# A change to a kernel

A Trainium2 kernel in raw Bass. Each change is traced through the code before it is run; then its result is given, and at the end why.

## The inputs

From the reference program:

~~~python
D_MODEL = 1024
BATCH = 1
SEQ = 256
DEPTH = 2
DEC_BATCH = 1
DEC_SEQ = 256
PAST_LEN = 128
N_MIXERS = 2
N_A_LAYERS = (DEPTH + 1) // 2
N_B_LAYERS = DEPTH // 2
N_HEADS = 4
HEAD_DIM = D_MODEL // N_HEADS
CHUNK = 128
N_GATE_COLS = 4 * N_HEADS
M_INIT = -1e30
HEAD_NORM_EPS = 1e-6
CONV_W = 3
N_EXPERTS = 16
N_GROUPS = 4
EXPERTS_PER_GROUP = N_EXPERTS // N_GROUPS
TOP_K = 2
D_EXPERT = 256
LN_EPS = 1e-5
ALPHA = (2.0 * DEPTH) ** 0.25
BETA = (8.0 * DEPTH) ** -0.25
kernel_name = "hybrid_mlstm_shortconv_grouped_moe_encoder"
F32 = jnp.float32
_drawn_inputs = setup_inputs
def setup_inputs(seed: int = 0) -> dict:
    key = jax.random.key(seed)
    ks = jax.random.split(key, 20)
    d = D_MODEL
    i_bias = _normal(ks[5], (N_A_LAYERS, 2, N_HEADS), 0.1)
    f_bias = jnp.linspace(3.0, 6.0, N_HEADS, dtype=F32)[None, None, :] + _normal(ks[6], (N_A_LAYERS, 2, N_HEADS), 0.1)
    b_gate = jnp.stack([i_bias, f_bias], axis=2).reshape(N_A_LAYERS, N_GATE_COLS)
    return {
        "x_prompt": _normal(ks[0], (BATCH, SEQ, d), 1.0),
        "x_sample": _normal(ks[1], (DEC_BATCH, DEC_SEQ, d), 1.0),
        "router_w": _normal(ks[2], (d, N_EXPERTS), d ** -0.5),
        "router_b": _normal(ks[3], (N_EXPERTS,), 0.01),
        "mlstm_w_in": _normal(ks[4], (N_A_LAYERS, d, 4 * d + N_GATE_COLS), d ** -0.5),
        "mlstm_b_gate": b_gate,
        "mlstm_norm_g": 1.0 + _normal(ks[7], (N_A_LAYERS, d), 0.02),
        "mlstm_w_out": _normal(ks[8], (N_A_LAYERS, d, d), BETA * d ** -0.5),
        "conv_w_in": _normal(ks[9], (N_B_LAYERS, d, 3 * d), d ** -0.5),
        "conv_w": _normal(ks[10], (N_B_LAYERS, CONV_W, d), CONV_W ** -0.5),
        "conv_w_out": _normal(ks[11], (N_B_LAYERS, d, d), BETA * d ** -0.5),
        "ln1_g": 1.0 + _normal(ks[12], (DEPTH, d), 0.02),
        "ln1_b": _normal(ks[13], (DEPTH, d), 0.02),
        "moe_w_gu": _normal(ks[14], (DEPTH, N_EXPERTS, d, 2 * D_EXPERT), d ** -0.5),
        "moe_w_down": _normal(ks[15], (DEPTH, N_EXPERTS, D_EXPERT, d), BETA * D_EXPERT ** -0.5),
        "ln2_g": 1.0 + _normal(ks[16], (DEPTH, d), 0.02),
        "ln2_b": _normal(ks[17], (DEPTH, d), 0.02),
    }
def setup_inputs(seed=0):
    import zlib
    import numpy as np
    out = dict(_drawn_inputs(seed))
    spreads = {}
    factors = {}
    for name, (base, spread) in spreads.items():
        noise = np.random.default_rng([zlib.crc32(name.encode()), seed]).standard_normal(out[name].shape)
        drawn = base * np.exp(spread * noise) if base else spread * noise
        out[name] = __import__('jax').numpy.asarray(drawn.astype(out[name].dtype))
    for name, factor in factors.items():
        out[name] = (out[name] * factor).astype(out[name].dtype)
    return out
~~~

## The kernel

This version passes the check below. Parts that the changes do not touch are left out, as marked.

~~~python
from contextlib import ExitStack
import concourse.bass as bass
from concourse import mybir
ALU = mybir.AluOpType
ACT = mybir.ActivationFunctionType
AX = mybir.AxisListType
F32 = mybir.dt.float32
F32R = mybir.dt.float32r
I32 = mybir.dt.int32
U32 = mybir.dt.uint32
P = 128
NO_ROW = 2048.0
NEG = -1e30
class Steps:
    def __init__(self, engine, sem):
        self.engine, self.sem, self.n, self.turn = engine, sem, 0, 0
# ... lines 17 to 19 left out
    def wait(self, but=0):
        self.engine.wait_ge(self.sem, self.turn + self.n - but)
    def loop(self, turn, per_turn):
        self.turn, self.before, self.per_turn = turn * per_turn, self.n, per_turn
    def end(self, turns):
        assert self.n - self.before == self.per_turn, (self.n - self.before, self.per_turn)
        self.turn, self.n = 0, self.before + turns * self.per_turn
def trunk(nc, x_prompt, x_sample, router_w, router_b, mlstm_w_in, mlstm_b_gate, mlstm_norm_g, mlstm_w_out,
          conv_w_in, conv_w, conv_w_out, ln1_g, ln1_b, moe_w_gu, moe_w_down, ln2_g, ln2_b,
          y_prompt, y_sample, PLACES=P):
    S = x_prompt.shape[1]
    D = x_prompt.shape[2]
    T = 2 * S
    NT = T // P
    KC = D // P
    E = moe_w_gu.shape[1]
# ... lines 36 to 43 left out
    UNIT = 2048
    CG = 512
# ... lines 46 to 48 left out
    SPLIT_CONV = MIX1_UNITS + 2 * E
    HL_CREDIT = 2
    BANK_CREDIT = 8
    RING1, RINGM, RING2 = 4, 12, 6
    phases = [(RING1, MIX1_UNITS), (RINGM, MOE_UNITS), (RING2, MIX2_UNITS), (RINGM, MOE_UNITS)]
    before = []
# ... lines 55 to 60 left out
    with ctx:
        def sb(name, shape, dt=F32):
            return ctx.enter_context(nc.sbuf_tensor(name, shape, dt))
        def sem(name):
            return ctx.enter_context(nc.semaphore(name))
# ... lines 66 to 70 left out
        ln_g = sb("ln_g", [P, D])
        ln_b = sb("ln_b", [P, D])
        temp = sb("temp", [P, 3072])
        ident = sb("ident", [P, P])
        pick_head = sb("pick_head", [NH, NH, P])
        mask_fw, mask_bw = ln_b[:, 0:S], ln_b[:, S:2 * S]
        earlier = sb("earlier", [P, P], F32R)
# ... lines 78 to 91 left out
        taps = sb("taps", [P, 3, KC])
# ... lines 93 to 96 left out
        stats = sb("stats", [P, NT, 2, 6])
        mean_var = sb("mean_var", [P, NT, 2])
# ... lines 99 to 121 left out
        ps = ctx.enter_context(nc.psum_tensor("ps", [P, 8, 512], F32))
        x_dram = [nc.dram_tensor(f"x_of_experts_{n}", (T, D), F32, kind="Internal").ap() for n in range(2)]
        y_dram = [nc.dram_tensor(f"expert_out_{n}", (2 * T, D), F32, kind="Internal").ap() for n in range(2)]
        def raw(slot):
            return arena[:, slot * UNIT:(slot + 1) * UNIT]
# ... lines 127 to 161 left out
            temp[:, 2816 + 16 * n:2832 + 16 * n] for n in range(8))
        r_tops = temp[:, 2944:3072].rearrange("p (k n) -> p k n", k=2)
        r_gated = temp[:, 2752:2784].rearrange("p (k n) -> p k n", k=2)
        r_rank = temp[:, 2560:2688].rearrange("p (k n) -> p k n", k=2)
# ... lines 166 to 172 stand in the diff
        u_T = words(7 * UNIT, 2048).rearrange("p (c t) -> p c t", c=4)
        conv_T = words(8 * UNIT, 2048).rearrange("p (c t) -> p c t", c=4)
        g_T = words(9 * UNIT, 4096).rearrange("p (c t) -> p c t", c=KC)
        late_xT = words(3 * UNIT, 1024).rearrange("p (c s) -> p c s", c=KC)
# ... lines 177 to 184 left out
        s_hl = sem("unit_multiplied")
        s_bank = sem("bank_summed")
        s_free = sem("bank_evacuated")
        s_tr = sem("tile_half_transposed")
        s_xth = sem("xt_hi_ready")
        s_xtl = sem("xt_lo_ready")
# ... lines 191 to 225 left out
        s_xr = sem("x_tile_ready")
        s_xr3 = sem("x_last_tile_ready")
        s_st_x = sem("x_stored")
        s_out = sem("output_stored")
# ... lines 230 to 235 stand in the diff
        s_rexp = sem("router_exps_ready")
        s_chosen = sem("experts_chosen")
        s_rank = sem("places_multiplied")
# ... lines 239 to 252 left out
        s_ht = sem("hidden_transposed_read")
        s_dn = sem("down_multiplied")
        s_ye = sem("expert_result_read")
# ... lines 256 to 262 stand in the diff
        s_glx = sem("g_lo_ready")
        s_dve = sem("vector_steps")
        s_pool = sem("gpsimd_steps")
# ... lines 266 to 269 left out
        def raw_count(phase, u, turn=0):
            ring = phases[phase][0]
            return (turn + (before[phase][u % ring] + u // ring + 1)) * 16
        def wait_bank(eng, group, unit, c):
            if c < 3:
                eng.wait_ge(s_bank, group * 3 + (c + 1))
            else:
                eng.wait_ge(s_hl, unit + (HL_CREDIT + 1))
        def wait_x(eng, call, t):
            if t < NT - 1:
                eng.wait_ge(s_xr, (NT - 1) * call + t + 1)
            else:
                eng.wait_ge(s_xr3, call + 1)
        block = ctx.enter_context(nc.Block())
        @block.sync
        def _(sp):
# ... lines 286 to 288 left out
            def load(slot, src, k):
                sp.dma_start(raw(slot).rearrange("p (k n) -> p k n", k=k), src).then_inc(s_raw[slot], 16)
            w_in, w_out, cw_in, cw_out = mlstm_w_in[0], mlstm_w_out[0], conv_w_in[0], conv_w_out[0]
            for t in range(NT):
                sp.dma_start(x_in[:, t, :], x_tiles[t]).then_inc(s_x[t], 16)
                if t == 0:
                    sp.dma_start(gate_w[:, :, :], w_in[:, 4 * D:4 * D + 16].rearrange("(k p) n -> p k n", p=P)
                                 ).then_inc(s_par, 16)
                    sp.dma_start(gate_b[:, :], mlstm_b_gate.rearrange("o n -> n o")).then_inc(s_par, 16)
            u = 0
            for half in range(2):
                for part in range(4):
                    for kh in range(2):
                        if u >= RING1:
                            sp.wait_ge(s_lo, u - RING1 + 1)
                        load(u % RING1, rows4(w_in, 4 * kh, part * D + half * CG), 4)
                        u += 1
            for half in range(2):
                for kh in range(2):
                    sp.wait_ge(s_lo, u - RING1 + 1)
# ... lines 309 to 316 left out
            def expert_loads(layer, turn, first):
# ... lines 318 to 321 left out
                for j, k in (in_turn if first else later):
                    e = turn * 4 + j
                    u = 3 * j + k
                    if first and u in (9, 10):
                        if u == 9:
                            stores(2 * layer, tiles(x_dram[layer]), zn, s_st_x)
                            sp.wait_ge(s_st_x, 64 * (layer + 1))
                            sp.wait_ge(s_gat[0], 16 * (E // 2) * layer + 16)
                    elif first and layer == 0:
                        if u < RING1:
                            sp.wait_ge(s_lo, MIX1_UNITS - RING1 + 1 + u)
                        else:
                            sp.wait_ge(s_tr, 16)
                    elif first:
                        if u < RING2:
                            last = max(v for v in range(MIX2_UNITS) if v % RING2 == u)
                            sp.wait_ge(s_lo, SPLIT_CONV + last + 1)
                        else:
                            sp.wait_ge(s_glx, KC)
                    elif k < 2:
                        sp.wait_ge(s_lo, turn * 8 + (split_phase - 8 + 2 * j + k + 1))
                    else:
                        sp.wait_ge(s_dn, turn * 4 + (16 * layer - 4 + j + 1))
# ... lines 345 to 349 left out
            def late_loads(layer):
                L = late[layer]
                sp.wait_ge(s_routed, 1 + layer)
                n = sp.value_load(most[0:1, 0:1], min_val=0, max_val=T)
                with sp.If(n > PLACES):
                    sp.wait_ge(s_lo, SPLIT0[layer] + 2 * E)
                    sp.wait_ge(s_dn, 16 * layer + E)
                    for r in range(1, ROUNDS):
                        with sp.Fori(0, E) as e:
                            sp.wait_ge(L["free"], e + ((r - 1) * E + 1))
# ... lines 360 to 364 left out
                            sp.dma_start(raw(2).rearrange("p (k n) -> p k n", k=2),
                                         dn.rearrange("(k p) n -> p k n", p=P)).then_inc(L["w"], 16)
                    sp.wait_ge(L["free"], E * (ROUNDS - 1) + 1)
                    sp.wait_ge(L["sca"], 16 * E * (ROUNDS - 1))
            def come_back(layer):
                sp.wait_ge(s_st_x, 64 * (layer + 1))
                sp.wait_ge(s_lo, SPLIT0[layer] + 2 * E)
                sp.dma_start(x_back, x_dram[layer].rearrange("(t p) d -> p t d", p=P)).then_inc(s_xb, 16)
# ... lines 373 to 380 stand in the diff
            late_loads(0)
            order = [(cw_in, part * D + half * CG) for half in range(2) for part in (1, 2, 0)]
            order += [(cw_out, half * CG) for half in range(2)]
            def conv_load(u):
                w, c0 = order[u // 2]
                load(u % RING2, rows4(w, 4 * (u % 2), c0), 4)
            for u in range(RING2):
                if u % 3 < 2:
                    sp.wait_ge(s_lo, SPLIT0[0] + 2 * (12 + u // 3) + u % 3 + 1)
                else:
                    sp.wait_ge(s_dn, 12 + u // 3 + 1)
                conv_load(u)
            come_back(0)
            for u in range(RING2, MIX2_UNITS):
                sp.wait_ge(s_lo, SPLIT_CONV + u - RING2 + 1)
# ... lines 396 to 402 left out
            sp.wait_ge(s_out, 64)
        @block.tensor
        def _(pe):
# ... lines 406 to 409 left out
            def transpose_halves(stage, source, ready):
                for t in range(NT):
                    ready(t)
                    if stage == 0 and t == 2:
                        pe.wait_ge(s_nrow, 32)
                        pe.transpose(ps[:, 7, 0:4 * KC], norm_rows, ident[0:4 * KC, 0:4 * KC]).then_inc(s_nct, 1)
                    if stage == 0 and t == 3:
                        pe.wait_ge(s_ncol, 1)
                    for half in range(2):
                        if stage == 1 and half == 1:
                            pe.wait_ge(s_hb, 8)
                        for c in range(4):
                            f0 = (4 * half + c) * P
# ... lines 423 to 425 left out
            def unit_features(s, kh, bank0, before_bank, count):
                for c in range(4):
                    before_bank(c)
                    for k in range(4):
                        w = slice(k * CG + c * P, k * CG + (c + 1) * P)
                        x = 4 * kh + k
                        ins = products(ps[:, bank0 + c, :],
                                       [(w_hi[:, s, w], xt_hi[:, x, :]), (w_hi[:, s, w], xt_lo[:, x, :]),
                                        (w_lo[:, s, w], xt_hi[:, x, :])],
                                       kh == 0 and k == 0, kh == 1 and k == 3)
                    if c == 3:
                        ins.then_inc(s_hl, 1)
                    elif count:
                        ins.then_inc(s_bank, 1)
            def unit_tokens(s, kh, bank0, before_bank, count):
                for t in range(NT):
# ... lines 442 to 450 left out
                    if t == 3:
                        ins.then_inc(s_hl, 1)
                    elif count:
# ... lines 454 to 458 left out
                                    (w_l[:, k, :], xt_hi[:, k, tok])], k == 0, k == KC - 1)
                return ins
            def spin(n, bank):
# ... lines 462 to 467 stand in the diff
            transpose_halves(0, x_in, lambda t: pe.wait_ge(s_x[t], 16))
            pe.wait_ge(s_small, 2)
            pe.wait_ge(s_xtl, 8)
            small_times(gate_w_hi, gate_w_lo, slice(0, T)).then_inc(s_gmm, 1)
            pe.wait_ge(s_gb, 1)
            for kind in range(4):
                ins = pe.matmul(ps[0:NH, 4 + kind, :], ident[0:16, kind * NH:(kind + 1) * NH], gates_T,
# ... lines 475 to 484 left out
            with pe.Fori(0, 2) as half:
                for g in range(4):
                    for kh in range(2):
# ... lines 488 to 492 left out
                        else:
                            wait = nothing
                        (unit_features if g < 2 else unit_tokens)(kh, kh, 4 * (g % 2), wait, kh == 1)
# ... lines 496 to 548 left out
            def out_projection(layer, first_unit, first_bank, chunks_ready=0):
# ... lines 550 to 562 left out
                def raw_T(t, half):
                    pe.wait_ge(s_sum, 2 * NT * layer + (t + 1 if half == 0 else NT + t + 1))
                    for c in range(4):
                        f0 = (4 * half + c) * P
# ... lines 567 to 706 left out
            def late_experts(layer):
# ... lines 708 to 710 left out
                with pe.If(n > PLACES):
                    pe.wait_ge(s_ye, E * layer + E)
                    pe.nop().then_inc(L["free"], 1)
                    for r in range(1, ROUNDS):
# ... lines 715 to 720 left out
                        with pe.Fori(0, E) as e:
# ... lines 722 to 740 left out
                            for half in range(2):
                                for k in range(2):
                                    ins = pe.matmul(ps[:, 5 + half, :], h_T[:, 0, k, :],
                                                    raw(2)[:, k * D + half * CG:k * D + (half + 1) * CG],
# ... lines 745 to 747 left out
                            pe.nop().then_inc(L["free"], 1)
            router(0)
            experts(0)
# ... lines 751 to 762 stand in the diff
                tok = slice(b * S, (b + 1) * S)
                for c in chunks:
                    for k in range(4):
                        w = slice(k * CG + c * P, k * CG + (c + 1) * P)
# ... lines 767 to 771 left out
                    if b == 1 and c == 3:
                        ins.then_inc(s_hl, 1)
                    elif b == 1 and kh == 1:
# ... lines 775 to 786 stand in the diff
            conv_T(2)
            pe.wait_ge(s_lo, SPLIT_CONV + 2)
            request_features(1, 0, range(2))
            conv_T(3)
            request_features(1, 0, range(2, 4))
            pe.wait_ge(s_xtl, 24)
            request_features(0, 1, range(4))
            request_features(1, 1, range(4))
            for half in range(2):
                for g in range(3):
                    for kh in range(2):
                        if half == 0 and g == 0:
# ... lines 799 to 813 stand in the diff
                act.wait_ge(s_raw[slot], loaded)
                act.wait_ge(s_hl, n + 1)
                act.activation(w_hi[:, parity, :], raw(slot), ACT.Copy).then_inc(s_hi, 1)
            def halves_hi(stage, tiles=range(NT)):
# ... lines 818 to 824 stand in the diff
            def root(call, t):
                act.wait_ge(s_stat, NT * call + t + 1)
                act.activation(std[:, t:t + 1], mean_var[:, t, 1:2], ACT.Sqrt, bias=eps_ln[:, :]).then_inc(s_std, 1)
# ... lines 828 to 849 left out
            act.activation(gate_w_hi[:, :, :], gate_w[:, :, :], ACT.Copy).then_inc(s_act, 1)
# ... lines 851 to 856 left out
            with act.Fori(0, 2) as half:
                for g in range(4):
# ... lines 859 to 861 left out
                    for c in range(4):
                        wait_bank(act, half * 4 + g, half * 8 + (2 * g + 1), c)
                        bank = ps[:, 4 * (g % 2) + c, :]
                        if g == 0:
                            dst = qT[:, bass.ds(half * 4 + c, 1), :].rearrange("p o t -> p (o t)")
                            act.activation(dst, bank, ACT.Copy).then_inc(s_free, 1)
                        elif g == 1:
                            dst = kT[:, bass.ds(half * 4 + c, 1), :].rearrange("p o t -> p (o t)")
                            act.activation(dst, bank, ACT.Copy, scale=HD ** -0.5).then_inc(s_free, 1)
                        elif g == 2:
                            act.activation(v_ext[:, c, bass.ds(half * 2, 2), 0:HD],
                                           bank.rearrange("p (h d) -> p h d", h=2), ACT.Copy).then_inc(s_free, 1)
# ... lines 874 to 903 left out
            def experts(layer):
# ... lines 905 to 917 left out
                def result_read(e, j):
# ... lines 919 to 923 left out
                    act.activation(ye[:, j % 2, :], ps[:, 5:7, :].rearrange("p b n -> p (b n)"), ACT.Copy,
                                   scale=gate_slot[:, e:e + 1]).then_inc(s_ye, 1)
# ... lines 926 to 945 left out
            def late_experts(layer):
# ... lines 947 to 949 left out
                with act.If(n > PLACES):
                    act.wait_ge(s_sca[0], 16 * (E // 2) * (layer + 1))
                    for r in range(1, ROUNDS):
                        with act.Fori(0, E) as e:
                            n = e + ((r - 1) * E + 1)
                            act.wait_ge(L["tr"], n)
                            act.activation(late_xT.rearrange("p c s -> p (c s)"),
                                           ps[:, 0:2, :].rearrange("p b n -> p (b n)"), ACT.Copy).then_inc(L["xt"], 1)
# ... lines 958 to 960 left out
                            act.activation(h_T[:, 0].rearrange("p k s -> p (k s)"), ps[:, 4, 0:2 * P], ACT.Copy
                                           ).then_inc(L["ht"], 1)
                            act.wait_ge(L["dn"], n)
                            act.activation(ye[:, 0, :], ps[:, 5:7, :].rearrange("p b n -> p (b n)"), ACT.Copy,
                                           scale=gate_cur[:, 0:1]).then_inc(L["ye"], 1)
                            act.wait_ge(L["sca"], n * 16)
            def scale_residual(call):
                act.wait_ge(s_xb, 16 * (call // 2 + 1))
                for t in range(NT):
# ... lines 970 to 1000 stand in the diff
            late_experts(1)
            scale_residual(3)
            for t in range(NT):
                root(3, t)
        @block.vector
        def _(dve):
            step_done = Steps(dve, s_dve)
            def do(ins):
                step_done(ins)
                step_done.wait()
            def unit_lo(n, slot, parity):
                dve.wait_ge(s_hi, n + 1)
                dve.tensor_tensor(w_lo[:, parity, :], raw(slot), w_hi[:, parity, :].bitcast(F32), ALU.subtract
                                  ).then_inc(s_lo, 1)
            def half_lo(stage, t):
# ... lines 1016 to 1030 stand in the diff
                def scale_and_shift(t):
                    dve.wait_ge(s_std, 4 * call + t + 1)
# ... lines 1033 to 1040 stand in the diff
                stat(0)
# ... lines 1042 to 1051 stand in the diff
                if call == 1:
                    half_lo(3, 2)
                    half_lo(3, 3)
            dve.engine_nop().then_inc(s_hl, HL_CREDIT)
            dve.engine_nop().then_inc(s_free, BANK_CREDIT)
            dve.engine_nop().then_inc(s_hev, 4)
# ... lines 1058 to 1071 left out
            dve.tensor_scalar(gates_T, ps[0:16, 0, :], gate_b[:, :], None, ALU.add).then_inc(s_gb, 1)
# ... lines 1073 to 1089 left out
            dve.tensor_tensor(rout_const[:, :, :], spread[:, 2:4, :],
                              rout_b[:, :].unsqueeze(1).to_broadcast([P, 2, E]), ALU.add).then_inc(s_rc, 1)
# ... lines 1092 to 1199 left out
            def mixer_norm(layer, group, unit, slots):
                call = 2 * layer
                def summed(t, half):
                    wait_bank(dve, group + half, unit + 2 * half + 1, t)
# ... lines 1204 to 1206 left out
                    dve.scalar_tensor_tensor(out=part, in0=part, scalar=ALPHA, in1=ps[:, 4 * half + t, :],
                                             op0=ALU.mult, op1=ALU.add).then_inc(s_sum, 1)
                    dve.wait_ge(s_sum, 2 * NT * layer + NT * half + t + 1)
                    step_done(dve.bn_stats(stats[:, t, half, :], part))
                def centred(t):
# ... lines 1212 to 1214 left out
                    if t == 0:
                        dve.wait_ge(s_lnp, 16 + 32 * (call + 1))
                    dve.wait_ge(s_stat, NT * call + t + 1)
                    step_done(dve.scalar_tensor_tensor(out=zn[:, t, :], in0=z[:, t, :], scalar=mean_var[:, t, 0:1],
                                                       in1=ln_g[:, :], op0=ALU.subtract, op1=ALU.mult))
                    dve.wait_ge(s_std, NT * call + t + 1)
# ... lines 1221 to 1237 left out
                do(dve.tensor_tensor(per_token(r_log), ps[:, 0:NT, 0:E], wide(rstd[:, :], E), ALU.mult))
                do(dve.tensor_tensor(per_token(r_log), per_token(r_log),
                                     rout_const[:, layer, :].unsqueeze(1).to_broadcast([P, NT, E]), ALU.add))
                do(dve.tensor_reduce(r_one[:, :], per_token(r_log), AX.X, ALU.max))
# ... lines 1242 to 1253 stand in the diff
                in_order = group_first[:, :].unsqueeze(1).to_broadcast([P, NT * NG, GE])
                dve.wait_ge(s_rexp, layer + 1)
                g = groups(r_prob)
                step_done(dve.tensor_tensor(r_big, g[:, :, 0:2], g[:, :, 2:4], ALU.max))
# ... lines 1258 to 1382 left out
            def late_experts(layer):
# ... lines 1384 to 1386 left out
                with dve.If(n > PLACES):
                    dve.wait_ge(s_ye, E * layer + E)
                    dve.wait_ge(s_sca[0], 16 * (E // 2) * (layer + 1))
                    dve.wait_ge(s_sca[1], 16 * (E // 2) * (layer + 1))
                    for r in range(1, ROUNDS):
# ... lines 1392 to 1396 left out
                        dve.tensor_scalar(rows_of[:, :, :], ps[:, 7, 0:2 * E].rearrange("p (e c) -> p e c", c=2),
                                          NO_ROW, None, ALU.add).then_inc(L["tab"], 1)
                        dve.tensor_reduce(gate_slot[:, :], ps[:, 7, 2 * E:4 * E].rearrange("p (e c) -> p e c", c=2),
                                          AX.X, ALU.add).then_inc(L["tab"], 1)
                        dve.wait_ge(L["tab"], 2 * r)
                        with dve.Fori(0, E) as e:
                            n = e + ((r - 1) * E + 1)
                            dve.tensor_copy(gate_cur[:, :], gate_slot[:, bass.ds(e, 1)])
                            dve.tensor_copy(rows_cur[:, :, :], rows_of[:, bass.ds(e, 1), :]).then_inc(L["ix"], 1)
                            dve.wait_ge(L["silu"], n)
                            dve.tensor_tensor(h_tok[:, 0, :], ps[:, 2, FE:2 * FE], silu_g[:, 0, :], ALU.mult
# ... lines 1408 to 1412 left out
            late_experts(0)
            dve.wait_ge(s_cwt, 1)
            dve.tensor_copy(taps[:, :, :].rearrange("p w c -> p (w c)"), ps[:, 0, 0:3 * KC]).then_inc(s_taps, 1)
# ... lines 1416 to 1463 stand in the diff
            last_token, last_result = pool.to_reg(T - 1), pool.to_reg(2 * T - 1)
            x_tiles = [x_prompt[0, 0:P, :], x_prompt[0, P:S, :], x_sample[0, 0:P, :], x_sample[0, P:S, :]]
            def spread(row):
                return row.rearrange("(o n) -> o n", o=1).to_broadcast([P, D])
            done(pool.memset(ident[:, :], 0.0))
            done.wait()
            pool.affine_select(out=ident[:, :], in_=ident[:, :], compare_op=ALU.not_equal, fill=1.0, base=0,
# ... lines 1471 to 1477 left out
            pool.dma_start(ln_g[:, :], spread(mlstm_norm_g[0])).then_inc(s_lnp, 16)
# ... lines 1479 to 1510 left out
            pool.engine_nop().then_inc(s_const, 1)
# ... lines 1512 to 1524 left out
            def experts(layer):
                source, target = x_dram[layer], y_dram[layer]
# ... lines 1527 to 1536 left out
                def scatter(e, j):
                    pool.wait_ge(s_ye, e + (c0 + 1))
# ... lines 1539 to 1543 left out
                pool.engine_nop().then_inc(s_gi, 1)
# ... lines 1545 to 1560 left out
                with pool.If(n > PLACES):
                    for r in range(1, ROUNDS):
                        with pool.Fori(0, E) as e:
# ... lines 1564 to 1566 left out
                            pool.indirect_dma_start(out=xg[:, 0, :], out_offset=None, in_=source,
                                                    in_offset=bass.IndirectOffsetOnAxis(rows_cur[:, 0, 0:1], 0),
                                                    bounds_check=limit, oob_is_err=False).then_inc(L["gat"], 16)
                            pool.wait_ge(L["ye"], n)
                            pool.reg_add(limit, one_less[1], 1)
                            pool.indirect_dma_start(out=target,
                                                    out_offset=bass.IndirectOffsetOnAxis(rows_cur[:, 0, 1:2], 0),
# ... lines 1574 to 1584 stand in the diff
            for t in range(NT):
# ... lines 1586 to 1597 stand in the diff
def kernel(**inputs):
    import numpy as np
    import concourse.bacc as bacc
    from concourse.bass_utils import run_bass_kernel_spmd
# ... lines 1602 to 1613 left out
~~~

## The check

Each version is built for the chip and then run in the instruction-level simulator with its race detector on. The run must end, and the outputs must be finite and agree with the reference within bounds. A version can fail by a data race, a semaphore race, a deadlock, NaN or inf, wrong values, a read of memory that it has not written, or a refusal by the build. The simulator fills memory that was never written with NaN and refuses most reads of bytes that still belong to an earlier tile. The race detector takes semaphore waits and drains, with what follows from them, as order. Queue order serves between TensorE's matmuls and transposes, except in the row-tile case below; on another engine it does not order a compute instruction's write after an earlier compute instruction's read, whatever the distance. It also counts as data races, when nothing orders them, two engines on one PSUM bank and 32-partition quadrant, reads included; two matmuls from different row tiles of one tiling mode into one bank and quadrant; and two Pool instructions in which different Q7 cores both read or both write the same 16 partitions, the cores being counted from each operand's start partition. A wait on an engine's compute instruction covers its earlier compute instructions. Most reads of SBUF or PSUM bytes last written under another tensor's name are refused, padding included.

## Change 1, to the kernel above

~~~diff
--- before.py
+++ after.py
@@ -166,7 +166,7 @@
         norm_rows = temp[0:4 * KC, 2688:2816]
         rout_gb = temp[:, 0:512].rearrange("p (n c e) -> p n c e", n=4, c=KC)
         conv_rows = temp[0:3 * KC, 2560:2688]
-        y_back = [raw(slot)[:, 0:D] for slot in (6, 7, 8, 11)]
+        y_back = [raw(slot).rearrange("p (k d) -> p k d", k=2) for slot in (6, 7, 8, 11)]
         x_back = words(9 * UNIT, 4096).rearrange("p (t d) -> p t d", t=NT)
         zn = x_back
         c_T = words(6 * UNIT, 2048).rearrange("p (c t) -> p c t", c=4)
@@ -230,6 +230,7 @@
         s_xb = sem("expert_residual_loaded")
         s_yb = [[sem(f"result{k}_loaded{t}") for k in range(2)] for t in range(NT)]
         s_ax = sem("residual_scaled")
+        s_ysum = sem("results_summed")
         s_lg = sem("logits_multiplied")
         s_za = sem("router_tile_half_read")
         s_rlog = sem("logits_shifted")
@@ -256,7 +257,6 @@
         s_sca = [sem(f"scattered{b}") for b in range(2)]
         s_cev = sem("c_read")
         s_hev = sem("h_or_b_read")
-        s_conv = sem("convolved_ready")
         s_cwt = sem("taps_transposed")
         s_taps = sem("taps_ready")
         s_ghx = sem("g_hi_ready")
@@ -373,8 +373,9 @@
                 for b in range(2):
                     sp.wait_ge(s_sca[b], 16 * (E // 2) * (layer + 1))
                 for t in range(NT):
-                    row = T + t * P
-                    sp.dma_start(y_back[t], y_dram[layer][row:row + P, :]).then_inc(s_yb[t][1], 16)
+                    for k in range(2):
+                        row = k * T + t * P
+                        sp.dma_start(y_back[t][:, k, :], y_dram[layer][row:row + P, :]).then_inc(s_yb[t][k], 16)
             expert_loads(0, 0, True)
             for turn in range(1, 4):
                 expert_loads(0, turn, False)
@@ -462,6 +463,19 @@
                 for _ in range(n):
                     pe.matmul(ps[:, bank, :], ident[:, :], ident[:, :].unsqueeze(1).to_broadcast([P, 4, P]),
                               start=True, stop=True)
+            def summed_halves(t, source, first, last):
+                for half in range(2):
+                    ins = pe.matmul(ps[:, 2 * t + half, :], ident[:, :], source[:, half * CG:(half + 1) * CG],
+                                    start=first, stop=last)
+                return ins
+            def residual_in_bank(layer, t):
+                pe.wait_ge(s_ax, NT * layer + t + 1)
+                summed_halves(t, x_back[:, t, :], True, False)
+            def results_in_bank(layer, t):
+                for k in range(2):
+                    pe.wait_ge(s_yb[t][k], 16 * (layer + 1))
+                    ins = summed_halves(t, y_back[t][:, k, :], False, k == 1)
+                ins.then_inc(s_ysum, 1)
             nothing = lambda c: None
             pe.wait_ge(s_const, 1)
             spin(2, 7)
@@ -751,12 +765,10 @@
             late_experts(0)
             def conv_T(t):
                 wait_x(pe, 1, t)
-                if t >= 2:
-                    pe.wait_ge(s_xtl, 16 + 2 * (t - 2) + 2)
                 for half in range(2):
                     for c in range(4):
                         f0 = (4 * half + c) * P
-                        ins = pe.transpose(ps[:, 4 + 2 * (t % 2) + half, c * P:(c + 1) * P], z[:, t, f0:f0 + P],
+                        ins = pe.transpose(ps[:, 2 * t + half, c * P:(c + 1) * P], z[:, t, f0:f0 + P],
                                            ident[:, :])
                     ins.then_inc(s_tr, 1)
             def request_features(kh, b, chunks):
@@ -775,12 +787,16 @@
                         ins.then_inc(s_bank, 1)
             pe.wait_ge(s_cwl, 16)
             pe.transpose(ps[:, 0, 0:3 * KC], conv_rows[:, :], ident[0:3 * KC, 0:3 * KC]).then_inc(s_cwt, 1)
-            spin(18, 7)
+            pe.wait_ge(s_taps, 1)
+            pe.wait_ge(s_ye, E)
+            for t in range(1, NT):
+                residual_in_bank(0, t)
+            spin(4, 0)
+            for t in range(1, NT):
+                results_in_bank(0, t)
             conv_T(0)
-            spin(1, 3)
             conv_T(1)
-            spin(4, 3)
-            pe.wait_ge(s_taps, 1)
+            spin(2, 0)
             pe.wait_ge(s_xtl, 20)
             pe.wait_ge(s_lo, SPLIT_CONV + 1)
             request_features(0, 0, range(4))
@@ -799,15 +815,21 @@
                             continue
                         pe.wait_ge(s_lo, half * 6 + (SPLIT_CONV + 2 * g + kh + 1))
                         wait = nothing
-                        if kh == 0 and g == 0:
-                            wait = lambda c: pe.wait_ge(s_hev, half * 8 + (c + 1))
+                        if kh == 0 and half == 1 and g < 2:
+                            wait = lambda c, g=g: pe.wait_ge(s_hev, 4 + 4 * g + (c + 1))
                         if kh == 0 and g == 2:
                             wait = lambda c: pe.wait_ge(s_cev, half * 4 + (c + 1))
-                        unit_features(kh, kh, 4 * (g % 2), wait, kh == 1)
-            out_projection(1, SPLIT_CONV + 12, nothing, KC)
+                        unit_features(kh, kh, 4 * ((3 * half + g) % 2), wait, kh == 1)
+            out_projection(1, SPLIT_CONV + 12, lambda t: pe.wait_ge(s_hev, 12 + t + 1), KC)
             router(1)
             experts(1)
             late_experts(1)
+            pe.wait_ge(s_ye, 2 * E)
+            for t in range(1, NT):
+                residual_in_bank(1, t)
+            spin(4, 0)
+            for t in range(1, NT):
+                results_in_bank(1, t)
         @block.scalar
         def _(act):
             def unit_hi(n, slot, loaded, parity):
@@ -818,7 +840,7 @@
                 for t in tiles:
                     for half in range(2):
                         act.wait_ge(s_tr, 8 * stage + 2 * t + half + 1)
-                        bank = 4 * half + t if stage < 3 else 4 + 2 * (t % 2) + half
+                        bank = 4 * half + t if stage < 3 else 2 * t + half
                         act.activation(xt_hi[:, 4 * half:4 * half + 4, t * P:(t + 1) * P],
                                        ps[:, bank, :].rearrange("p (c s) -> p c s", c=4),
                                        ACT.Copy).then_inc(s_xth, 1)
@@ -970,31 +992,38 @@
                     act.activation(x_back[:, t, :], x_back[:, t, :], ACT.Copy, scale=ALPHA).then_inc(s_ax, 1)
             experts(0)
             late_experts(0)
+            scale_residual(1)
             unit_hi(SPLIT_CONV, 0, raw_count(2, 0), 0)
             unit_hi(SPLIT_CONV + 1, 1, raw_count(2, 1), 1)
-            scale_residual(1)
-            root(1, 0)
-            root(1, 1)
-            halves_hi(3, (0,))
-            root(1, 2)
-            halves_hi(3, (1,))
-            root(1, 3)
+            for t in range(NT):
+                root(1, t)
+                if t == 1:
+                    halves_hi(3, (0, 1))
             halves_hi(3, (2, 3))
-            with act.Fori(0, 2) as half:
-                for g in range(3):
-                    for kh in range(2):
-                        u = 2 * g + kh + 2
-                        if u < 8:
-                            unit_hi(half * 6 + (SPLIT_CONV + u), u % RING2, raw_count(2, u, half), kh)
-                    if g == 0:
-                        for c in range(4):
-                            wait_bank(act, half * 3 + 10, half * 6 + (SPLIT_CONV + 1), c)
-                            act.activation(c_T[:, c, :], ps[:, c, :], ACT.Copy).then_inc(s_cev, 1)
-            for c in range(KC):
-                act.wait_ge(s_conv, 4 * (c // 4 + 1))
-                act.wait_ge(s_hl, SPLIT_CONV + 12 + HL_CREDIT)
+            def conv_hi(u):
+                unit_hi(SPLIT_CONV + u, u % RING2, raw_count(2, u), u % 2)
+            def g_hi(c):
                 act.activation(xt_hi[:, c, :], g_T[:, c, :], ACT.Copy).then_inc(s_ghx, 1)
-            for n in (14, 15):
+            for half in range(2):
+                conv_hi(6 * half + 2)
+                conv_hi(6 * half + 3)
+                for c in range(4):
+                    wait_bank(act, half * 3 + 10, half * 6 + (SPLIT_CONV + 1), c)
+                    act.activation(c_T[:, c, :], ps[:, 4 * half + c, :], ACT.Copy).then_inc(s_cev, 1)
+                conv_hi(6 * half + 4)
+                conv_hi(6 * half + 5)
+                conv_hi(6 * half + 6)
+                if half == 0:
+                    conv_hi(7)
+            act.wait_ge(s_hev, 12)
+            act.wait_ge(s_hl, SPLIT_CONV + 11 + HL_CREDIT)
+            for c in range(4):
+                g_hi(c)
+            act.wait_ge(s_hl, SPLIT_CONV + 12 + HL_CREDIT)
+            for c in range(4, KC):
+                act.wait_ge(s_hev, 16 + c - 3)
+                g_hi(c)
+            for n in (13, 14, 15):
                 unit_hi(SPLIT_CONV + n, n % RING2, raw_count(2, n), n % 2)
             mixer_norm(1)
             experts(1)
@@ -1016,15 +1045,29 @@
                 for half in range(2):
                     dve.wait_ge(s_xth, 8 * min(stage, 2) + 2 * t + half + 1)
                     hb = xt_hi[:, 4 * half:4 * half + 4, t * P:(t + 1) * P]
-                    bank = 4 * half + t if stage < 3 else 4 + 2 * (t % 2) + half
+                    bank = 4 * half + t if stage < 3 else 2 * t + half
                     dve.tensor_tensor(xt_lo[:, 4 * half:4 * half + 4, t * P:(t + 1) * P],
                                       ps[:, bank, :].rearrange("p (c s) -> p c s", c=4),
                                       hb.bitcast(F32), ALU.subtract).then_inc(s_xtl, 1)
-            def expert_norm(call, sum_tile):
+            def expert_norm(call):
+                layer = call // 2
+                def halves(a):
+                    return a.rearrange("p (b n) -> p b n", b=2)
+                def first_sum():
+                    dve.wait_ge(s_yb[0][0], 16 * (layer + 1))
+                    dve.wait_ge(s_ax, NT * layer + 1)
+                    do(dve.tensor_tensor(z[:, 0, :], y_back[0][:, 0, :], x_back[:, 0, :], ALU.add))
+                    dve.wait_ge(s_yb[0][1], 16 * (layer + 1))
+                    do(dve.tensor_tensor(z[:, 0, :], y_back[0][:, 1, :], z[:, 0, :], ALU.add))
+                def total(t):
+                    return halves(z[:, 0, :]) if t == 0 else ps[:, 2 * t:2 * t + 2, :]
                 def stat(t):
-                    sum_tile(t)
+                    if t == 0:
+                        first_sum()
+                    else:
+                        dve.wait_ge(s_ysum, (NT - 1) * layer + t)
                     for hf in range(2):
-                        step_done(dve.bn_stats(stats[:, t, hf, :], z[:, t, hf * CG:(hf + 1) * CG]))
+                        step_done(dve.bn_stats(stats[:, t, hf, :], total(t)[:, hf, :]))
                     step_done.wait()
                     dve.bn_aggr(mean_var[:, t, :], stats[:, t, :, :].rearrange("p a b -> p (a b)")
                                 ).then_inc(s_stat, 1)
@@ -1033,8 +1076,8 @@
                     step_done(dve.reciprocal(rstd[:, t:t + 1], std[:, t:t + 1]))
                     if t == 0:
                         dve.wait_ge(s_lnp, 16 + 32 * (call + 1))
-                    do(dve.scalar_tensor_tensor(out=z[:, t, :], in0=z[:, t, :], scalar=mean_var[:, t, 0:1],
-                                                in1=ln_g[:, :], op0=ALU.subtract, op1=ALU.mult))
+                    do(dve.scalar_tensor_tensor(out=halves(z[:, t, :]), in0=total(t), scalar=mean_var[:, t, 0:1],
+                                                in1=halves(ln_g[:, :]), op0=ALU.subtract, op1=ALU.mult))
                     dve.scalar_tensor_tensor(out=z[:, t, :], in0=z[:, t, :], scalar=rstd[:, t:t + 1],
                                              in1=ln_b[:, :], op0=ALU.mult, op1=ALU.add
                                              ).then_inc(s_xr if t < NT - 1 else s_xr3, 1)
@@ -1042,10 +1085,10 @@
                 stat(1)
                 scale_and_shift(0)
                 scale_and_shift(1)
-                stat(2)
                 if call == 1:
                     half_lo(3, 0)
                     half_lo(3, 1)
+                stat(2)
                 stat(3)
                 scale_and_shift(2)
                 scale_and_shift(3)
@@ -1242,12 +1285,6 @@
                 dve.tensor_tensor(per_token(r_log), per_token(r_log), wide(r_one[:, :], E), ALU.subtract
                                   ).then_inc(s_rlog, 1)
                 scaled(NT - 1)
-            def expert_sum(call):
-                def f(t):
-                    for k in range(2):
-                        dve.wait_ge(s_yb[t][k], 16 * (call // 2 + 1))
-                    do(dve.tensor_tensor(z[:, t, :], y_back[t], x_back[:, t, :], ALU.add))
-                return f
             def choose(layer):
                 wide = lambda a, n: a.unsqueeze(2).to_broadcast(list(a.shape) + [n])
                 groups = lambda a: a.rearrange("p (g e) -> p g e", e=GE)
@@ -1416,48 +1453,51 @@
             dve.wait_ge(s_taps, 1)
             unit_lo(SPLIT_CONV, 0, 0)
             unit_lo(SPLIT_CONV + 1, 1, 1)
-            expert_norm(1, expert_sum(1))
-            per_half = 4 * 3
-            with dve.Fori(0, 2) as half:
-                step_done.loop(half, per_half)
-                for g in range(3):
-                    for kh in range(2):
-                        u = 2 * g + kh + 2
-                        unit_lo(half * 6 + (SPLIT_CONV + u), u % RING2, kh)
-                    for c in range(4):
-                        if g == 1:
-                            wait_bank(dve, half * 3 + 11, half * 6 + (SPLIT_CONV + 3), c)
-                            dve.wait_ge(s_cev, half * 4 + (c + 1))
-                            dve.tensor_tensor(u_T[:, c, :], ps[:, 4 + c, :], c_T[:, c, :], ALU.mult
-                                              ).then_inc(s_hev, 1)
-                        elif g == 2:
-                            wait_bank(dve, half * 3 + 12, half * 6 + (SPLIT_CONV + 5), c)
-                            dst = g_T[:, bass.ds(half * 4 + c, 1), :].rearrange("p o t -> p (o t)")
-                            dve.tensor_tensor(dst, ps[:, c, :], conv_T[:, c, :], ALU.mult).then_inc(s_hev, 1)
-                    if g == 1:
-                        dve.wait_ge(s_hev, half * 8 + 8)
-                        for c in range(4):
-                            tap = lambda w: taps[:, w, bass.ds(half * 4 + c, 1)]
-                            u2 = u_T[:, c, :].rearrange("p (b t) -> p b t", b=2)
-                            o2 = conv_T[:, c, :].rearrange("p (b t) -> p b t", b=2)
-                            do(dve.tensor_scalar(o2, u2, tap(1), None, ALU.mult))
-                            do(dve.scalar_tensor_tensor(out=o2[:, :, 1:S], in0=u2[:, :, 0:S - 1], scalar=tap(0),
-                                                        in1=o2[:, :, 1:S], op0=ALU.mult, op1=ALU.add))
-                            do(dve.scalar_tensor_tensor(out=o2[:, :, 0:S - 1], in0=u2[:, :, 1:S], scalar=tap(2),
-                                                        in1=o2[:, :, 0:S - 1], op0=ALU.mult, op1=ALU.add))
-                    if g == 2:
-                        dve.wait_ge(s_hev, half * 8 + 12)
-                        dve.engine_nop().then_inc(s_conv, 4)
-                step_done.end(2)
-            for c in range(KC):
+            expert_norm(1)
+            def conv_lo(u):
+                unit_lo(SPLIT_CONV + u, u % RING2, u % 2)
+            def g_lo(c):
                 dve.wait_ge(s_ghx, c + 1)
                 dve.tensor_tensor(xt_lo[:, c, :], g_T[:, c, :], xt_hi[:, c, :].bitcast(F32), ALU.subtract
                                   ).then_inc(s_glx, 1)
+            for half in range(2):
+                group = half * 3 + 10
+                for u in range(2, 6):
+                    conv_lo(6 * half + u)
+                for c in range(4):
+                    wait_bank(dve, group + 1, half * 6 + (SPLIT_CONV + 3), c)
+                    dve.wait_ge(s_cev, half * 4 + (c + 1))
+                    dve.tensor_tensor(u_T[:, c, :], ps[:, 4 * (1 - half) + c, :], c_T[:, c, :], ALU.mult
+                                      ).then_inc(s_hev, 1)
+                dve.wait_ge(s_hev, half * 8 + 8)
+                for c in range(4):
+                    tap = lambda w: taps[:, w, 4 * half + c:4 * half + c + 1]
+                    u2 = u_T[:, c, :].rearrange("p (b t) -> p b t", b=2)
+                    o2 = conv_T[:, c, :].rearrange("p (b t) -> p b t", b=2)
+                    do(dve.tensor_scalar(o2, u2, tap(1), None, ALU.mult))
+                    do(dve.scalar_tensor_tensor(out=o2[:, :, 1:S], in0=u2[:, :, 0:S - 1], scalar=tap(0),
+                                                in1=o2[:, :, 1:S], op0=ALU.mult, op1=ALU.add))
+                    do(dve.scalar_tensor_tensor(out=o2[:, :, 0:S - 1], in0=u2[:, :, 1:S], scalar=tap(2),
+                                                in1=o2[:, :, 0:S - 1], op0=ALU.mult, op1=ALU.add))
+                conv_lo(6 * half + 6)
+                if half == 1:
+                    for c in range(4):
+                        g_lo(c)
+                for c in range(4):
+                    wait_bank(dve, group + 2, half * 6 + (SPLIT_CONV + 5), c)
+                    dve.tensor_tensor(g_T[:, 4 * half + c, :], ps[:, 4 * half + c, :], conv_T[:, c, :], ALU.mult
+                                      ).then_inc(s_hev, 1)
+                dve.wait_ge(s_hev, half * 8 + 12)
+                if half == 0:
+                    conv_lo(7)
+            for c in range(4, KC):
+                g_lo(c)
+            conv_lo(13)
             mixer_norm(1, 16, SPLIT_CONV + 12, (14 % RING2, 15 % RING2))
             choose(1)
             experts(1)
             late_experts(1)
-            expert_norm(3, expert_sum(3))
+            expert_norm(3)
         @block.gpsimd
         def _(pool):
             done = Steps(pool, s_pool)
@@ -1574,11 +1614,6 @@
                                                     in_=ye[:, 0, :], in_offset=None,
                                                     bounds_check=limit, oob_is_err=False).then_inc(L["sca"], 16)
                             pool.wait_ge(L["sca"], n * 16)
-            def first_results(layer):
-                for t in range(NT):
-                    pool.wait_ge(s_ax, NT * layer + t + 1)
-                    pool.dma_start(x_back[:, t, :], y_dram[layer][t * P:(t + 1) * P, :], accum_op=ALU.add
-                                   ).then_inc(s_yb[t][0], 16)
             pool.wait_ge(s_e, 8)
             norm_weights(0, ln1_g[0], ln1_b[0])
             pool.wait_ge(s_mb, 8)
@@ -1586,12 +1621,10 @@
                 pool.dma_start(z[:, t, :], x_tiles[t]).then_inc(s_res[t], 16)
             norm_end(0)
             experts(0)
-            first_results(0)
             norm_end(1)
             norm_weights(2, ln1_g[1], ln1_b[1])
             norm_end(2)
             experts(1)
-            first_results(1)
             norm_end(3)
 _INS = ["x_prompt", "x_sample", "router_w", "router_b", "mlstm_w_in", "mlstm_b_gate", "mlstm_norm_g", "mlstm_w_out",
         "conv_w_in", "conv_w", "conv_w_out", "ln1_g", "ln1_b", "moe_w_gu", "moe_w_down", "ln2_g", "ln2_b"]
~~~

### Trace

1. Hunks in order.
- `y_back`: each of slots 6, 7, 8, 11 becomes a `[P, 2, D]` view.
- Semaphores: `s_ysum` added, `s_conv` removed.
- SP `come_back`: both expert results are loaded per tile, raising `s_yb[t][k]`.
- PE helpers: identity matmuls sum `x_back` and `y_back` into banks 2t and 2t+1.
- `conv_T`: banks become `2 * t + half`, and the `s_xtl` wait goes.
- PE layer 1 start: `spin(18, 7)`, `spin(1, 3)` and `spin(4, 3)` become the sums, `spin(4, 0)` and `spin(2, 0)`.
- PE features: the bank group is `4 * ((3 * half + g) % 2)`, with new `s_hev` waits. Final sums are added after `late_experts(1)`.
- ACT: stage 3 banks are `2 * t + half`, and the conv loop is unrolled.
- DVE: `half_lo` banks change, `expert_norm` reads PSUM totals, the conv loop is unrolled, and `expert_sum` goes.
- Pool: `first_results` goes.

2. Loads. With k = 0, 1 and D = 1024, a slot of `UNIT = 2048` words holds exactly two rows. Slots 6, 7, 8 and 11 miss `x_back`, which covers slots 9 and 10. Do any readers of old weights remain there? `come_back` waits for `s_lo` at `SPLIT0[layer] + 2 * E` and for both `s_sca` totals. A scatter follows `s_ye`, which follows the last down matmul, so the down weights in slots 8 and 11 are finished too. The accumulating Pool DMA had produced `s_yb[t][0]`; SP now produces it, once per layer, so waits of 16 and 32 match.

3. PE sums. For t = 1, 2, 3 the banks are 2-3, 4-5 and 6-7. `residual_in_bank` uses start=True over a whole 512-column bank, then k=0 and k=1 accumulate with start=False. `spin(4, 0)` touches bank 0 only, so no flag in banks 2-7 is cleared between. Operands are SBUF, outputs PSUM, N = 512: one bank each. `pe.wait_ge(s_ye, E)` puts the reads of banks 5 and 6 before the writes. Bank 0's `taps` read is ordered by `pe.wait_ge(s_taps, 1)`.

4. DVE totals. Tile 0 is summed in SBUF after `s_yb[0][0]`, `s_ax` and `s_yb[0][1]`. Tiles 1 to 3 wait for `s_ysum` at 3*layer + t, and each tile's last matmul gives one increment. An instruction here has at most one PSUM tensor: `total(t)` with `ln_g` in SBUF. That is legal.

5. `conv_T(1)` writes banks 2 and 3. Their earlier readers are `bn_stats` and the first `scalar_tensor_tensor` on `total(1)`. `wait_x(pe, 1, 1)` needs `s_xr` >= 5, raised by tile 1's second `scalar_tensor_tensor` after `do` waited. Ordered. Tiles 2 and 3 in banks 4-7 close the same way through `s_xr` >= 6 and `s_xr3` >= 2.

6. Now the spins beside the transposes. PE order is `conv_T(0)`, `conv_T(1)`, `spin(2, 0)`, `pe.wait_ge(s_xtl, 20)`. For t = 0, half = 0, `conv_T` writes `ps[:, 0, c * P:(c + 1) * P]` for c = 0..3, the whole of bank 0. `spin(2, 0)` then writes `ps[:, 0, :]` twice with start=True. Who still has to read bank 0?
- ACT `halves_hi(3, (0, 1))`: bank `2 * t + half` = 0, after `s_tr` >= 25.
- DVE `half_lo(3, 0)`: bank 0, after `s_xth` >= 17.

7. Does a PE wait cover those reads before the spin? The last one is `wait_x(pe, 1, 1)` within `conv_T(1)`, satisfied by `scale_and_shift(1)`. On DVE, `half_lo(3, 0)` is issued after `scale_and_shift(1)`, so that wait cannot cover it. On ACT, `halves_hi` comes after `root(1, 1)`. It may start as soon as `s_tr` rises, and nothing on PE awaits `s_xth`. The wait for `s_xtl` >= 20, which covers all four reads of tiles 0 and 1, stands after the spin. In the old code the transposes used banks 4-7 and the spin used bank 3, so no such wait was needed.

8. Consequence. A TensorE write and ScalarE and VectorE reads meet on bank 0 in all quadrants with no order. The Trainium skill's PSUM page describes two engines on one bank and quadrant at once as a collision, and asks for semaphore guards by bank. The values suffer as well: the spin leaves copies of the identity where tile 0's first four chunks were. On PE's queue the two matmuls follow `conv_T(1)` directly, while DVE must first await `s_xth`, so the low half would probably be taken from identity data.

9. Could something earlier stop the run? Every wait up to this point has a producer. ACT does `scale_residual(1)`, the two `unit_hi`, then root 0 and root 1. DVE runs stat 0, stat 1, scale 0 and scale 1 without needing tiles 2 and 3. `halves_hi` for tiles 0 and 1 needs only `conv_T(0)` and `conv_T(1)`. No cycle.

10. The later rotation. Half 1, g = 0 writes banks 4-7 after `s_hev` >= 4 + c + 1, with the credit of 4 plus half 0's u reads. g = 1 writes banks 0-3 after 8 + c + 1, half 0's last reads. g = 2 waits for `s_cev` >= 4 + c + 1, the c reads of banks 4-7. `out_projection` takes `s_hev` >= 12 + t + 1, half 1's u reads of banks 0-3. These agree with DVE's `4 * (1 - half) + c` and `4 * half + c`.

11. `g_hi(0..3)` waits for `s_hev` >= 12 and for `s_hl` at `SPLIT_CONV + 11 + HL_CREDIT`, so unit 10, the last kh = 0 reader, is done. `g_lo` for those chunks follows `conv_lo(12)`, and ACT's `conv_hi(12)` precedes them. No cycle shows. In the final sums `spin(4, 0)` touches bank 0 only, and DVE's tile 0 total lives in SBUF.

12. Ranking: the unguarded `spin(2, 0)` over bank 0 exists on every schedule, since no semaphore orders it with either reader. Wrong values would come from the same fault, but the race detector should report it first. The forecast is a data race on PSUM bank 0 between PE's spin and the stage 3 reads of tile 0.

Verdict before the run: it fails with a data race (chance of passing: 4 in 100).

### Result

The version failed with a data race.

~~~text
PsumBankConflict: PSUM bank conflict (core 0): Activation READ(ps) and the earlier PE WRITE(ps) both use PSUM bank 0, partitions 0-31, and nothing orders them: the earlier instruction is PE instruction #1916 and engine Activation is only synchronized with PE instructions through #1902.
Prior Instruction I-2649 :  PE Matmult out=[dt.float32@ps_set:[[4096, 128], [1, 512]]] in=[dt.float32@ident_set:[[128, 128], [0, 4], [1, 128]], dt.float32@ident_set:[[128, 128], [1, 128]]] start_tensor_calc=True stop_tensor_calc=True tile_size=(128, 128) tile_position=(0, 0) 
Current Instruction I-5404 : ACT Activation wait:S[tile_half_transposed]>=25 out=[dt.float32r@xt_hi_set:[[4096, 128], [512, 4], [1, 128]]] in=[dt.float32@ps_set:[[4096, 128], [1, 512]], 0, 1, 0] func=ActivationFunctionType.Copy  update:S[xt_hi_ready]++1
~~~

## Trying a fix

Steps 6 to 8 already found it: the Matmult of `ident` with start_tensor_calc=True is `spin(2, 0)`, PE #1916. The `S[tile_half_transposed]>=25` Activation, synchronized only through PE #1902, is `halves_hi(3, (0, 1))`. The spin must follow `pe.wait_ge(s_xtl, 20)`.

~~~diff
--- before.py
+++ after.py
@@ -797,6 +797,6 @@
             conv_T(0)
             conv_T(1)
+            pe.wait_ge(s_xtl, 20)
             spin(2, 0)
-            pe.wait_ge(s_xtl, 20)
             pe.wait_ge(s_lo, SPLIT_CONV + 1)
             request_features(0, 0, range(4))
~~~

`s_xtl` >= 20 follows `half_lo` of tiles 0 and 1, which waited for ACT's reads, so both readers of bank 0 precede the spin. `request_features(0, 0, range(4))` then follows on PE's own queue. No count changes, and the producers of `s_xtl` do not depend on the spin, so no cycle arises. Left-out lines and the untested bank rotation and final sums could hide a second fault. Chance of passing: 80 in 100.

The patched version passed the check.

The pass confirms that the spin after `s_xtl` >= 20 meets no unread tile in bank 0, and it met no second fault; the patched version was not run on a chip. The patch cures the fault and keeps both spin matmuls, but they no longer lie between `conv_T(1)` and the `s_xtl` wait. Before `conv_T(0)` bank 0 was free too, so "must" in the try is too strong. The bank rotation and the final sums were not tested alone.

## Why change 1 failed

A filler matmul is a real write: its bank needs every pending ScalarE and VectorE read ordered before it. The check counts two engines on one PSUM bank and quadrant as a race where nothing orders them, and the Trainium skill's PSUM page asks for semaphore guards by bank and quadrant, with by bank as the simple form.

In the old code stage 3 used banks 4-7, the spins after `conv_T(0)` used bank 3, and `spin(18, 7)` came before the transposes.

A run on a chip could go wrong as well: for accesses that overlap in time that page gives `PSUM_COLLISION` and wrong reads, and even without overlap in time the spin can replace tile 0's data with identity copies.

The trace in hindsight. The forecast was right, by the right cause. Steps 6 and 7 decided it: they put the spin between `conv_T(1)` and the `s_xtl` wait, and named both readers of bank 0. Step 8's order, with DVE taking its low half from identity data, is hedged and was not run; the message names only the ACT pair. Steps 10 and 11 found no fault in the bank rotation and the `g_hi` order; the patched version keeps those lines and passes, which supports them in the simulator. Step 9's lack of a deadlock agrees with that pass. Step 3 rests on left-out lines for other earlier readers of banks 2 to 7. The trace named no second fault, and the run showed none.

To carry over. When a change moves PSUM results or a filler matmul to another bank, recheck each filler near them: every pending ScalarE or VectorE access to the bank and quadrants that it writes must be ordered before it, and no accumulation group may be open there.
